# A change to a kernel

A Trainium2 kernel in raw Bass. Each change is traced through the code before it is run; then its result is given, and at the end why.

## The inputs

From the reference program:

~~~python
D_MODEL = 1024
BATCH = 1
SEQ = 512
DEPTH = 2
MEM_LEN = 256
D_FF = ((8 * D_MODEL // 3 + 255) // 256) * 256
D_MIX = D_MODEL
W_A = 3 * D_MIX // 8
W_B = 3 * D_MIX // 8
W_C = D_MIX - W_A - W_B
RG_BLOCK = 64
RG_HEADS = W_A // RG_BLOCK
RG_CONV_K = 4
RG_C = 8.0
GLA_HEADS = 4
GLA_DV = W_B // GLA_HEADS
GLA_DK = GLA_DV // 2
GLA_RANK = 16
GLA_TAU = 16.0
GLA_CHUNK = 64
CONV_K = 31
CONV_GROUPS = 4
XA_HEADS = 4
XA_HEAD_DIM = D_MODEL // XA_HEADS
ALPHA = (2.0 * DEPTH) ** 0.25
BETA = (8.0 * DEPTH) ** -0.25
EPS = 1e-5
SPLIT_SIZES = (W_A, W_A, GLA_HEADS * GLA_DK, GLA_HEADS * GLA_DK, W_B, W_B, GLA_RANK, 2 * W_C)
N_IN_COLS = 2 * W_A + 2 * GLA_HEADS * GLA_DK + 2 * W_B + GLA_RANK + 2 * W_C
kernel_name = "hybrid_rglru_gla_conformer_deepnorm"
~~~

The reference program's inputs, by name, type and shape:

~~~text
x: float32 [1, 512, 1024]
mem: float32 [1, 256, 1024]
ffn1_w_in: float32 [2, 1024, 5632]
ffn1_w_out: float32 [2, 2816, 1024]
ln1_g: float32 [2, 1024]
ln1_b: float32 [2, 1024]
mix_w_in: float32 [2, 1024, 2448]
rg_conv_w: float32 [2, 4, 384]
rg_conv_b: float32 [2, 384]
rg_w_r: float32 [2, 6, 64, 64]
rg_b_r: float32 [2, 384]
rg_w_i: float32 [2, 6, 64, 64]
rg_b_i: float32 [2, 384]
rg_lambda: float32 [2, 384]
gla_w_gate: float32 [2, 16, 192]
gla_b_gate: float32 [2, 192]
gla_norm_g: float32 [2, 96]
cv_dw_w: float32 [2, 31, 256]
cv_dw_b: float32 [2, 256]
cv_gn_g: float32 [2, 256]
cv_gn_b: float32 [2, 256]
mix_w_out: float32 [2, 1024, 1024]
ln2_g: float32 [2, 1024]
ln2_b: float32 [2, 1024]
xa_w_q: float32 [2, 1024, 1024]
xa_w_kv: float32 [2, 1024, 2048]
xa_w_o: float32 [2, 1024, 1024]
ln3_g: float32 [2, 1024]
ln3_b: float32 [2, 1024]
ffn2_w_in: float32 [2, 1024, 5632]
ffn2_w_out: float32 [2, 2816, 1024]
ln4_g: float32 [2, 1024]
ln4_b: float32 [2, 1024]
~~~

## The kernel

This version passes the check below. Parts that the changes do not touch are left out, as marked.

~~~python
import concourse.bass as bass
from concourse import mybir
from contextlib import ExitStack
F32 = mybir.dt.float32
F32R = mybir.dt.float32r
U32 = mybir.dt.uint32
ALU = mybir.AluOpType
ACT = mybir.ActivationFunctionType
AX = mybir.AxisListType
LAYERS = 2
SEQ = 512
D = 1024
# ... lines 13 to 15 left out
KT = D // P
# ... lines 17 to 21 left out
AT, CT = W_A // P, W_C // P
RG_K, CONV_K = 4, 31
# ... lines 24 to 26 left out
DVT = 3
MIXK = AT + HEADS + CT
MIXT = AT + DVT + CT
# ... lines 30 to 33 left out
S_IN = (0, 119)
S_OUT = (44, 163)
S_MIX, S_K, S_MIXOUT, S_V, S_Q, S_AO = 60, 79, 87, 95, 103, 111
# ... lines 37 to 39 left out
def slot_width(s):
    if S_OUT[0] <= s < S_MIX or s >= S_OUT[1]:
        return FT // 2 * P
    if S_MIX + V_SLOT <= s < S_MIX + V_SLOT + 2:
# ... lines 44 to 63 left out
def x_count(layer, n, k, h=0):
# ... lines 65 to 74 left out
V_DB = V_DW + CONV_K * CT
# ... lines 76 to 94 left out
def pieces(s):
    if S_MIXOUT <= s < S_V:
        return 2 + HEADS
    if s - S_MIX == MIX_SLOT["k", 0]:
        return 3
    return HEADS if s - S_MIX in [MIX_SLOT["g", j] for j in range(DVT)] else 1
# ... lines 101 to 116 left out
def hybrid_decoder(nc, x_in, mem_in, consts_in, vecs_in, mats_in, w_in1, w_out1, w_in2, w_out2,
                   w_mix, w_v, w_mixout, w_kv, w_q, w_o, out):
    ctx = ExitStack()
    with ctx:
        def sb(name, shape, dt=F32):
            return ctx.enter_context(nc.sbuf_tensor(name, shape, dt))
        def sem(name):
            return ctx.enter_context(nc.semaphore(name))
        x = sb("x", [P, KT, SEQ])
        act_hi = sb("act_hi", [P, KT, SEQ], F32R)
        act_lo = sb("act_lo", [P, KT, SEQ], F32R)
# ... lines 128 to 138 left out
        norm_gain = sb("norm_gain", [P, DVT])
        lam = sb("lam", [P, 13 * AT])
        with ExitStack() as part:
            h_hi = part.enter_context(nc.sbuf_tensor("h_hi", [P, FT, SEQ], F32R))
            h_lo = part.enter_context(nc.sbuf_tensor("h_lo", [P, FT, SEQ], F32R))
# ... lines 144 to 160 left out
        psum = ctx.enter_context(nc.psum_tensor("psum", [P, 8, SEQ], F32))
# ... lines 162 to 166 left out
        def bank(b, rows=P, cols=SEQ):
# ... lines 168 to 185 left out
        XA_W, U_W = SEQ + RG_K - 1, SEQ + CONV_K - 1
# ... lines 187 to 194 left out
        CC = [tile(18 + t) for t in range(CT)]
        SQ = [u_pad[:, t, 0:SEQ] for t in range(CT)]
# ... lines 197 to 217 left out
        def mixed_tile(k):
            kind, i = MIXED[k]
            return {"r": XC, "c": CC, "h": OO}[kind][i]
# ... lines 221 to 230 left out
        gate_silu = sem("gate_silu")
        h_made = sem("h_made")
        h_split = sem("h_split")
        z_added = sem("z_added")
        z_squared = sem("z_squared")
        z_summed = sem("z_summed")
        stats_ready = sem("stats_ready")
        var_ready = sem("var_ready")
        root_ready = sem("root_ready")
        half_done = sem("half_done")
        mean_squared = sem("mean_squared")
        y_centered = sem("y_centered")
        evac = sem("evac")
        lam_log, lam_q, lam_tanh, lam_ready = (sem("lam_log"), sem("lam_q"), sem("lam_tanh"),
                                               sem("lam_ready"))
        xc_ready = sem("xc_ready")
        rg_gate_ready = sem("rg_gate_ready")
        rg_gate_read = sem("rg_gate_read")
        rg_factors = sem("rg_factors")
        rg_scanned = sem("rg_scanned")
        gla_gate_ready = sem("gla_gate_ready")
        gla_log = sem("gla_log")
        gla_cum = sem("gla_cum")
        gla_exp = sem("gla_exp")
        gla_qk = sem("gla_qk")
        ktok_ready, ktok_read = sem("ktok_ready"), sem("ktok_read")
        u_ready, state_ready = sem("u_ready"), sem("state_ready")
        score_ready, score_masked = sem("score_ready"), sem("score_masked")
        o_ready, o_read = sem("o_ready"), sem("o_read")
        rms_ready, rms_root = sem("rms_ready"), sem("rms_root")
        conv_done = sem("conv_done")
        gn_mean, gn_centered, gn_squared = sem("gn_mean"), sem("gn_centered"), sem("gn_squared")
# ... lines 263 to 268 stand in the diff
        kv_split = sem("kv_split")
        q_hi_made, q_split = sem("q_hi_made"), sem("q_split")
        qk_ready = sem("qk_ready")
        max_ready = sem("max_ready")
        exp_ready = sem("exp_ready")
        probs_ready = sem("probs_ready")
        pT_ready, pT_hi_made, pT_split = sem("pT_ready"), sem("pT_hi_made"), sem("pT_split")
        ctx_ready, ctx_hi_made, ctx_split = sem("ctx_ready"), sem("ctx_hi_made"), sem("ctx_split")
        x_finished = sem("x_finished")
        out_stored = sem("out_stored")
        pool_wait_carrier, dve_wait_carrier = sem("pool_wait_carrier"), sem("dve_wait_carrier")
        block = ctx.enter_context(nc.Block())
        @block.sync
        def _(sp):
            def begin(layer, s):
                n = layer * SLOTS + s
                if n >= RAW:
                    sp.wait_ge(slot_split, n - RAW + 1)
                return raw[:, n % RAW, 0:slot_width(s)], raw_loaded[n % RAW]
            def rows(dram, n):
                return dram[bass.ds(n, 1)].rearrange("a p n -> (a p) n")
            def by_tile(t):
                return t.rearrange("p (k c) -> p k c", c=P)
            def load(dram, layer, s, i, per_layer):
                to, loaded = begin(layer, s)
                sp.dma_start(to, rows(dram, layer * per_layer + i)).then_inc(loaded, 16)
            def stage(dram, layer, s0, n, per_layer=None, first=0):
                for i in range(n):
                    load(dram, layer, s0 + i, first + i, per_layer or n)
            def mix_tile(layer, kind, i):
                return rows(w_mix, layer * len(MIX_TILES) + MIX_AT[kind, i])
            def first_keys(layer, s):
# ... lines 301 to 313 left out
            def mixed_weights(layer, s, m):
# ... lines 315 to 317 left out
                for h in range(HEADS):
                    sp.dma_start(by_tile(to[h * 32:(h + 1) * 32, AT * P:(AT + DVT) * P]),
                                 src[0:DV, (AT + h) * P:(AT + h + 1) * P].rearrange(
                                     "(j i) c -> i j c", j=DVT)).then_inc(loaded, 16)
                sp.dma_start(to[:, (AT + DVT) * P:MIXT * P],
                             src[:, (AT + HEADS) * P:MIXK * P]).then_inc(loaded, 16)
            for layer in range(0, LAYERS):
                stage(w_in1, layer, S_IN[0], 44)
                stage(w_out1, layer, S_OUT[0], 16)
                for s in range(MIX_SLOTS):
                    if V_SLOT <= s < V_SLOT + 2:
                        load(w_v, layer, S_MIX + s, s - V_SLOT, 2)
# ... lines 330 to 334 left out
                    if (kind, i) == ("k", 0):
                        first_keys(layer, S_MIX + s)
                    elif kind == "g":
                        head_gates(layer, S_MIX + s, i)
                    else:
                        load(w_mix, layer, S_MIX + s, MIX_AT[kind, i], len(MIX_TILES))
                stage(w_kv, layer, S_K, 8, 16)
                for m in range(KT):
                    mixed_weights(layer, S_MIXOUT + m, m)
                stage(w_kv, layer, S_V, 8, 16, 8)
                stage(w_q, layer, S_Q, 8)
                stage(w_o, layer, S_AO, 8)
                stage(w_in2, layer, S_IN[1], 44)
# ... lines 348 to 355 left out
        def _(pool):
            def split(layer, s):
                n = layer * SLOTS + s
                pool.wait_ge(w_hi_made, n + 1)
                width = slot_width(s)
                nc.gpsimd.tensor_tensor(w_lo[:, n % SPLIT, 0:width], raw[:, n % RAW, 0:width],
                                        w_hi[:, n % SPLIT, 0:width].bitcast(F32),
                                        ALU.subtract).then_inc(slot_split, 1)
            def split_first_x():
                for k in range(KT):
                    pool.wait_ge(x_hi_made, k + 1)
                    nc.gpsimd.tensor_tensor(act_lo[:, k, :], x[:, k, :],
                                            act_hi[:, k, :].bitcast(F32),
                                            ALU.subtract).then_inc(x_split, 1)
            def split_x(layer, n, h, k):
                cols = HALVES[h]
                pool.wait_ge(x_hi_made, x_count(layer, n, k + 1, h))
                nc.gpsimd.tensor_tensor(act_lo[:, k:k + 2, cols], x[:, k:k + 2, cols],
                                        act_hi[:, k:k + 2, cols].bitcast(F32),
                                        ALU.subtract).then_inc(x_split, 2)
            def after_norm(layer, s, x_layer, n):
                split(layer, s)
                split_x(x_layer, n, 0, 0)
                split(layer, s + 1)
                for h in range(2):
                    for k in range(0 if h else 2, KT, 2):
                        split_x(x_layer, n, h, k)
            def slots(layer, s0, s1):
                for s in range(s0, s1):
                    split(layer, s)
            for layer in range(0, LAYERS):
                if layer == 0:
                    slots(layer, 0, 2)
                    split_first_x()
                else:
# ... lines 391 to 403 stand in the diff
        def _(pe):
            def passes(o, a_hi, a_lo, b_hi, b_lo, start, stop):
                nc.tensor.matmul(o, a_hi, b_hi, start=start, stop=False)
                nc.tensor.matmul(o, a_hi, b_lo, start=False, stop=False)
                return nc.tensor.matmul(o, a_lo, b_hi, start=False, stop=stop)
            def weight(r, u):
                return w_hi[:, r, u * P:(u + 1) * P], w_lo[:, r, u * P:(u + 1) * P]
            def act(k):
                return act_hi[:, k, :], act_lo[:, k, :]
            def hi_ready(layer, s):
                pe.wait_ge(w_hi_made, layer * SLOTS + s + 1)
            def slot_ready(layer, s):
                pe.wait_ge(slot_split, layer * SLOTS + s + 1)
            def tile_of(layer, s, o, operand, n, start=True, stop=True, hi_arrived=None,
                        lo_arrived=None):
                r = ring(layer, s)
                hi_ready(layer, s)
                for k in range(n):
                    hi = weight(r, k)[0]
                    b_hi, b_lo = operand(k)
                    if hi_arrived:
                        hi_arrived(k)
                    nc.tensor.matmul(o, hi, b_hi, start=start and k == 0, stop=False)
                    if lo_arrived:
                        lo_arrived(k)
                    nc.tensor.matmul(o, hi, b_lo, start=False, stop=False)
                slot_ready(layer, s)
                for k in range(n):
                    last = nc.tensor.matmul(o, weight(r, k)[1], operand(k)[0],
                                            start=False, stop=stop and k == n - 1)
                last.then_inc(slot_multiplied, 1)
            def tokens_of(layer, s, n, outs, a_hi, a_lo, width, k0, summed=None):
# ... lines 436 to 452 left out
            def first_pair(layer, s, n, hi_arrived, lo_arrived, act=act):
                slot_ready(layer, s)
                slot_ready(layer, s + 1)
                for k in range(n):
# ... lines 457 to 462 left out
                    lo_arrived(k)
# ... lines 464 to 474 left out
            def first_pair_by_halves(layer, s, x_layer, n):
                def hi_by_hi(g, k, cols, start=False):
                    nc.tensor.matmul(psum[:, g, cols], weight(ring(layer, s + g), k)[0],
                                     act_hi[:, k, cols],
                                     start=start, stop=False)
                def lo_by_hi(g, k, cols):
                    nc.tensor.matmul(psum[:, g, cols], weight(ring(layer, s + g), k)[1],
                                     act_hi[:, k, cols],
                                     start=False, stop=False)
                def hi_by_lo(g, k, cols, stop=False):
                    return nc.tensor.matmul(psum[:, g, cols], weight(ring(layer, s + g), k)[0],
                                            act_lo[:, k, cols],
# ... lines 487 to 567 left out
            def ffn(layer, f, n):
                base = layer * (2 * FT) + f * FT
                def pair(i):
                    s = S_IN[f] + 2 * i
# ... lines 572 to 576 left out
                if f == 0 and layer == 0:
                    first_pair(layer, S_IN[f], KT, *first_x())
                elif f == 0:
                    first_pair_by_halves(layer, S_IN[f], layer - 1, 3)
                else:
                    first_pair_by_halves(layer, S_IN[f], layer, 2)
# ... lines 583 to 633 left out
            def mixer(layer):
                E = layer * EVACS
                def project(kind, i):
# ... lines 637 to 641 left out
                    tile_of(layer, S_MIX + MIX_SLOT[kind, i], bank(MIX_BANK[kind, i]), act, KT)
# ... lines 643 to 658 left out
                def values():
                    pe.wait_ge(rg_gate_read, layer * 6 + 6)
                    pe.wait_ge(gla_exp, layer * 2 + 2)
                    for s in range(2):
                        tokens_of(layer, S_MIX + V_SLOT + s, 4,
                                  [bank(4 + t, P, W_B) for t in range(TT)],
                                  act_hi, act_lo, W_B, s * 4)
# ... lines 666 to 704 left out
                def output(j):
# ... lines 706 to 724 left out
                    last.then_inc(o_ready, 1)
                def mean_squares():
                    pe.wait_ge(block32_set, 1)
                    for j in range(DVT):
                        pe.wait_ge(o_read, layer * DVT + j + 1)
                        last = nc.tensor.matmul(bank(4), block32[:, :], OSQ[j], start=j == 0,
                                                stop=j == DVT - 1)
                    last.then_inc(rms_ready, 1)
                def group_norm(t, source, ready, signal):
                    pe.wait_ge(ready, layer * CT + t + 1)
                    nc.tensor.matmul(bank(CONV_BANK[t]), block64, source[t],
                                     start=True, stop=True).then_inc(signal, 1)
                def memory_key(m):
                    if m == 0:
                        pe.wait_ge(mem_split, layer + 1)
                    if m < 2:
                        pe.wait_ge(evac, E + EV["ya", m + 1])
                    else:
                        pe.wait_ge(kv_read, layer * 12 + m - 1)
                    tile_of(layer, S_K + m, bank((m + 1) % 2, P, MEM),
                            lambda k: (mem_hi[:, k, :], mem_lo[:, k, :]), KT)
                first_pair_by_halves(layer, S_MIX, layer, 0)
                project("xa", 2)
                project("cg", 0)
                pe.wait_ge(vectors_loaded, (layer + 1) * VECTOR_LOADS * 16)
                project("ca", 0)
                recurrent_gates(0)
                recurrent_gates(1)
                project("k", 0)
                recurrent_gates(2)
                project("k", 1)
                linear_gates()
                project("q", 0)
                project("q", 1)
                project("cg", 1)
                project("ca", 1)
                values()
                project("g", 0)
                turned_keys()
                scores(0)
                project("g", 1)
                scores(1)
                update(0)
                update(1)
# ... lines 769 to 796 stand in the diff
                    tokens_of(layer, S_V + 4 * half + s, 2,
# ... lines 798 to 807 stand in the diff
                def q_tile(m):
                    if m >= 2:
                        pe.wait_ge(q_split, layer * KT + m - 1)
                    if m == 0:
                        pe.wait_ge(kv_read, layer * 12 + 11)
                        tile_of(layer, S_Q, bank(0), act, KT, True, True, *x_arrived(layer, 1))
                        return
                    if m == 1:
                        pe.wait_ge(kv_read, layer * 12 + 12)
                    tile_of(layer, S_Q + m, bank(m % 2), act, KT)
                def scores(h):
                    pe.wait_ge(kv_split, layer * 2 + 2)
                    pe.wait_ge(q_split, layer * KT + 2 * h + 2)
                    if h >= 1:
                        pe.wait_ge(exp_ready, layer * XH + h)
                    for t in range(TT):
                        o = psum[:, 2 + t // 2, t % 2 * MEM:(t % 2 + 1) * MEM]
                        cols = slice(t * P, (t + 1) * P)
                        for u in range(2):
                            k = 2 * h + u
                            last = passes(o, q_hi[:, k, cols], q_lo[:, k, cols],
                                          kT_hi[:, k, :], kT_lo[:, k, :], u == 0, u == 1)
                    last.then_inc(qk_ready, 1)
                def turn(h):
                    pe.wait_ge(probs_ready, layer * XH + h + 1)
                    if h >= 1:
                        pe.wait_ge(pT_split, layer * XH + h)
                    for t in range(TT):
                        for m in range(2):
                            last = nc.tensor.transpose(psum[:, 4 + m, t * P:(t + 1) * P],
                                                       probs[:, h % 2, t, m * P:(m + 1) * P], ident)
                    last.then_inc(pT_ready, 1)
# ... lines 840 to 903 left out
        def _(act):
# ... lines 905 to 921 left out
            def step(layer, s):
                w_hi_of(layer * SLOTS + s + SPLIT)
            w_hi_of(0)
            w_hi_of(1)
            for k in range(KT):
                act.wait_ge(x_loaded[k // 2], 16)
                A(act_hi[:, k, :], x[:, k, :], ACT.Copy).then_inc(x_hi_made, 1)
# ... lines 929 to 948 left out
            def scaled(layer, n, k):
                affine(layer, n, k, slice(0, SEQ))
                act.drain()
                A(act_hi[:, k, :], x[:, k, :], ACT.Copy).then_inc(x_hi_made, 1)
            def scaled_pair(layer, n, h, k):
# ... lines 954 to 960 left out
                A(act_hi[:, k:k + 2, cols], x[:, k:k + 2, cols], ACT.Copy).then_inc(x_hi_made, 2)
# ... lines 962 to 976 left out
            def ffn(layer, f, n):
                base = layer * (2 * FT) + f * FT
                s0 = layer * SLOTS + S_IN[f]
# ... lines 980 to 1011 left out
            def mixer(layer):
                def read(kind, i):
                    step(layer, S_MIX + MIX_SLOT[kind, i])
# ... lines 1015 to 1025 left out
                def square_o(j):
                    act.wait_ge(o_ready, layer * DVT + j + 1)
                    A(OSQ[j], bank(5 + j), ACT.Square).then_inc(o_read, 1)
# ... lines 1029 to 1033 left out
                def group_square(t):
                    act.wait_ge(gn_centered, layer * CT + t + 1)
                    A(SQ[t], CC[t], ACT.Square).then_inc(gn_squared, 1)
                def group_root(t):
                    act.wait_ge(gn_var, layer * CT + t + 1)
                    A(SQ[t], bank(CONV_BANK[t]), ACT.Abs_reciprocal_sqrt, bias=small[:, 47:48])
                    act.drain()
                    A(GN_ROOT2[t], SQ[t], ACT.Square).then_inc(gn_root, 1)
                def group_silu(t):
                    act.wait_ge(gn_scaled, layer * CT + t + 1)
                    A(CC[t], CC[t], ACT.Silu, scale=vec(V_GG + t), bias=vec(V_GB + t))
                def memory_key(m):
                    step(layer, S_K + m)
                    A(k_st[:, m, :], bank((m + 1) % 2, P, MEM), ACT.Copy).then_inc(kv_read, 1)
                def hi(k):
                    kind, i = MIXED[k]
                    if kind == "r":
                        act.wait_ge(rg_mixed, layer * AT + i + 1)
                    if kind == "h":
                        act.wait_ge(head_mixed, layer * DVT + i + 1)
                    A(act_hi[:, k, :], mixed_tile(k), ACT.Copy).then_inc(mixed_hi, 1)
                for t in range(AT):
                    A(xa_pad[:, t, RG_K - 1:], read("xa", t), ACT.Copy).then_inc(evac, 1)
                A(CC[0], read("cg", 0), ACT.Sigmoid).then_inc(evac, 1)
                step(layer, S_MIX + MIX_SLOT["ca", 0])
# ... lines 1059 to 1071 left out
                    A(CU[g], bank(6 + g), ACT.Abs, bias=vec(V_BG + g))
                    A(bank(6 + g), bank(6 + g), ACT.Identity, bias=vec(V_BG + g))
                act.drain()
                for g in range(2):
                    A(CU[g], CU[g], ACT.Exp, scale=-1.0)
                act.drain()
                for g in range(2):
                    A(CU[g], CU[g], ACT.Ln, bias=1.0).then_inc(gla_log, 1)
                A(QQ[0], read("q", 0), ACT.Copy).then_inc(evac, 1)
                for t in range(AT):
                    A(RR[t], TH[t], ACT.Sqrt).then_inc(rg_factors, 1)
                for g in range(2):
                    act.wait_ge(gla_cum, layer * 2 + g + 1)
                    A(EB[g], bank(6 + g), ACT.Exp, scale=1 / 16)
                    A(KI[g], bank(6 + g), ACT.Exp, scale=-1 / 16)
                    if g:
                        A(QQ[1], read("q", 1), ACT.Copy).then_inc(evac, 1)
                    A(GP[g], GP[g], ACT.Exp, scale=1 / 16).then_inc(gla_exp, 1)
                A(CC[1], read("cg", 1), ACT.Sigmoid).then_inc(evac, 1)
                step(layer, S_MIX + MIX_SLOT["ca", 1])
                for s in range(2):
                    step(layer, S_MIX + V_SLOT + s)
                for t in range(TT):
                    A(v_tok[:, t, :], bank(4 + t, P, W_B), ACT.Copy).then_inc(evac, 1)
                A(GG[0], read("g", 0), ACT.Silu).then_inc(evac, 1)
                act.wait_ge(ktok_ready, layer + 1)
                A(k_tok[:, :, :].rearrange("p t e -> p (t e)"),
                  psum[:, 6:8, :].rearrange("p b s -> p (b s)"), ACT.Copy).then_inc(ktok_read, 1)
                A(GG[1], read("g", 1), ACT.Silu).then_inc(evac, 1)
                act.wait_ge(gla_qk, layer * 2 + 2)
                A(GG[2], read("g", 2), ACT.Silu).then_inc(evac, 1)
                act.wait_ge(score_ready, layer * 2 + 2)
# ... lines 1104 to 1154 stand in the diff
                A(v_st[:, 1, SEQ:], bank(V_BANK[1] + 1), ACT.Copy).then_inc(kv_read, 1)
                act.wait_ge(kv_split, layer * 2 + 2)
                def q_tile(m):
                    step(layer, S_Q + m)
                    A(q_hi[:, m, :], bank(m % 2), ACT.Copy).then_inc(q_hi_made, 1)
                def exps(h):
                    act.wait_ge(max_ready, layer * XH + h + 1)
                    if h >= 2:
                        act.wait_ge(pT_ready, layer * XH + h - 1)
                    for t in range(TT):
                        last = A(probs[:, h % 2, t, :],
                                 psum[:, 2 + t // 2, t % 2 * MEM:(t % 2 + 1) * MEM],
                                 ACT.Exp, scale=XSCALE,
                                 bias=small[:, 24 + h % 2 * 4 + t:25 + h % 2 * 4 + t],
                                 accum_out=small[:, 32 + h % 2 * 4 + t:33 + h % 2 * 4 + t])
                    last.then_inc(exp_ready, 1)
                def turned(h):
                    act.wait_ge(pT_ready, layer * XH + h + 1)
                    if h >= 1:
                        act.wait_ge(ctx_ready, layer * KT + 2 * h)
                    A(pT_hi[:, :, :], psum[:, 4:6, :], ACT.Copy).then_inc(pT_hi_made, 1)
                def context(h):
                    for e in range(2):
                        act.wait_ge(ctx_ready, layer * KT + 2 * h + e + 1)
                        A(q_hi[:, 2 * h + e, :], bank(6 + e), ACT.Copy).then_inc(ctx_hi_made, 1)
                for m in range(3):
                    q_tile(m)
                for h in range(XH - 1):
                    exps(h)
                    if h >= 1:
                        context(h - 1)
                    q_tile(2 * h + 3)
# ... lines 1187 to 1194 left out
                for m in range(KT - 2):
                    step(layer, S_AO + m)
# ... lines 1197 to 1202 left out
                scaled_by_halves(layer, 2, layer * SLOTS + S_IN[1], square_b)
            for layer in range(0, LAYERS):
# ... lines 1205 to 1214 left out
                for h in range(HEADS):
                    act.dma_start(norm_gain[h * 32:(h + 1) * 32, :].rearrange("i (j n) -> i j n", n=1),
                                  gain.rearrange("(j i) n -> i j n", j=DVT),
# ... lines 1218 to 1224 left out
        def _(dve):
# ... lines 1226 to 1257 left out
            def variance(layer, n, h, eps):
                v = var[:, tokens_in(n, h)]
                V.tensor_tensor(v, square_mean_of(n, h), v, ALU.subtract)
# ... lines 1261 to 1270 left out
            def norm(layer, n, eps):
                def centered(k):
                    V.tensor_tensor(x[:, k, :], x[:, k, :], mean_of(n, 0), ALU.subtract)
                dve.wait_ge(mean_squared, group(layer, n, 0))
                for k in range(2):
                    centered(k)
                variance(layer, n, 0, eps)
                for k in range(2, KT // 2):
                    centered(k)
                scale(layer, n, 0)
                for k in range(KT):
                    if k >= KT // 2:
                        centered(k)
# ... lines 1284 to 1286 left out
            def centered_pair(n, h, k):
                cols = HALVES[h]
                m = mean_of(n, h).rearrange("p (a s) -> p a s", a=1).to_broadcast([P, 2, HALF])
                V.tensor_tensor(x[:, k:k + 2, cols], x[:, k:k + 2, cols], m, ALU.subtract)
# ... lines 1291 to 1310 left out
            def ffn(layer, f, n):
                base = layer * (2 * FT) + f * FT
                for i in range(FT):
                    h, hi, lo = work[:, 2 + i % 2, :], h_hi[:, i, :], h_lo[:, i, :]
                    done(layer, S_IN[f] + 2 * i + 1)
# ... lines 1316 to 1319 left out
                    V.tensor_copy(hi, h)
                    dve.drain()
                    V.tensor_tensor(lo, h, hi.bitcast(F32), ALU.subtract).then_inc(h_split, 1)
# ... lines 1323 to 1332 left out
            def decay_rates(layer):
# ... lines 1334 to 1345 left out
                V.tensor_tensor(l(8), l(6), l(3), ALU.subtract)
# ... lines 1347 to 1358 left out
            def mixer(layer):
# ... lines 1360 to 1374 left out
                def gated_input(t):
                    done(layer, S_MIX + MIX_SLOT["ca", t])
                    dve.wait_ge(evac, E + EV["cg", t])
                    V.tensor_tensor(u_pad[:, t, CONV_K - 1:], CC[t], bank(CONV_BANK[t]), ALU.mult)
                def taps(t, j0, j1):
                    total = bank(CONV_BANK[t])
                    for j in range(j0, j1):
                        dve.drain()
                        w = vec(V_DW + j * CT + t)
                        if j == 0:
                            V.tensor_scalar(total, u_pad[:, t, 0:SEQ], w, vec(V_DB + t),
                                            ALU.mult, ALU.add)
                        elif j < CONV_K - 1:
                            V.scalar_tensor_tensor(total, u_pad[:, t, j:j + SEQ], w, total,
                                                   ALU.mult, ALU.add)
                        else:
                            V.scalar_tensor_tensor(CC[t], u_pad[:, t, j:j + SEQ], w, total,
                                                   ALU.mult, ALU.add).then_inc(conv_done, 1)
# ... lines 1393 to 1403 left out
                def decays(g):
                    b = bank(6 + g)
                    dve.wait_ge(gla_log, layer * 2 + g + 1)
                    V.scalar_tensor_tensor(b, b, 0.0, CU[g], ALU.min, ALU.subtract)
                    dve.drain()
                    V.tensor_tensor_scan(b, not_start, b, 0.0, ALU.mult, ALU.add)
                    dve.drain()
                    c = b.rearrange("p (n c) -> p n c", c=CHUNK)
                    end = ends[:, g * NCHUNK:(g + 1) * NCHUNK].rearrange("p (n c) -> p n c", c=1)
                    V.tensor_copy(end, c[:, :, CHUNK - 1:CHUNK])
                    dve.drain()
                    V.tensor_tensor(GP[g].rearrange("p (n c) -> p n c", c=CHUNK),
                                    end.to_broadcast([P, NCHUNK, CHUNK]), c,
                                    ALU.subtract).then_inc(gla_cum, 1)
                def decayed(g):
                    dve.wait_ge(gla_exp, layer * 2 + g + 1)
                    V.scalar_tensor_tensor(QQ[g], QQ[g], DK ** -0.5, EB[g], ALU.mult, ALU.mult)
                    V.tensor_tensor(KI[g], KK[g], KI[g], ALU.mult)
                    V.tensor_tensor(GP[g], KK[g], GP[g], ALU.mult).then_inc(gla_qk, 1)
                def next_state(n):
                    dve.drain()
                    dve.wait_ge(u_ready, layer * (NCHUNK - 1) + n + 1)
                    for g in range(2):
                        u = psum[:, U_BANK[n % 4], g * DV:(g + 1) * DV]
                        if n == 0:
                            last = V.tensor_copy(state[:, 0, g, :], u)
                        else:
                            e = (n + 1) * CHUNK - 1
                            last = V.scalar_tensor_tensor(state[:, n, g, :], state[:, n - 1, g, :],
                                                          EB[g][:, e:e + 1], u, ALU.mult, ALU.add)
                    last.then_inc(state_ready, 1)
                def mask(g):
                    dve.wait_ge(score_ready, layer * 2 + g + 1)
                    m = score_mask.rearrange("p (a c) -> p a c", a=1).to_broadcast([P, 2 * TT, P])
                    V.copy_predicated(SCORES[g].rearrange("p (t c) -> p t c", c=P), m,
                                      psum[:, 4:6, :].rearrange("p b (t c) -> p (b t) c", c=P)
# ... lines 1440 to 1446 stand in the diff
                    b = bank(4)
                    dve.wait_ge(rms_root, layer + 1)
                    V.scalar_tensor_tensor(b, b, EPS, RS2, ALU.add, ALU.mult)
                    dve.drain()
                    V.scalar_tensor_tensor(b, b, -3.0, RS, ALU.add, ALU.mult)
                    dve.drain()
                    for j in range(DVT):
                        V.scalar_tensor_tensor(OO[j], OO[j], -0.5, b, ALU.mult,
                                               ALU.mult).then_inc(head_mixed, 1)
                def split_memory():
                    dve.wait_ge(mem_hi_made, layer + 1)
                    V.tensor_tensor(mem_lo, mem_raw, mem_hi.bitcast(F32),
                                    ALU.subtract).then_inc(mem_split, 1)
                def recurrent(t):
                    dve.wait_ge(evac, E + EV["ya", t])
                    V.tensor_tensor(XC[t], XC[t], YA[t], ALU.mult).then_inc(rg_mixed, 1)
                def centered(t):
                    dve.wait_ge(gn_mean, layer * CT + t + 1)
                    V.tensor_tensor(CC[t], CC[t], bank(CONV_BANK[t]), ALU.subtract).then_inc(
                        gn_centered, 1)
                def grouped(t):
                    b = bank(CONV_BANK[t])
                    dve.wait_ge(gn_root, layer * CT + t + 1)
                    V.scalar_tensor_tensor(b, b, EPS, GN_ROOT2[t], ALU.add, ALU.mult)
                    dve.drain()
                    V.scalar_tensor_tensor(b, b, -3.0, SQ[t], ALU.add, ALU.mult)
                    dve.drain()
                    V.scalar_tensor_tensor(CC[t], CC[t], -0.5, b, ALU.mult, ALU.mult).then_inc(
                        gn_scaled, 1)
                dve.wait_ge(vectors_loaded, (layer + 1) * VECTOR_LOADS * 16)
                V.memset(xa_pad[:, :, 0:RG_K - 1], 0.0)
                V.memset(u_pad[:, :, 0:CONV_K - 1], 0.0)
                V.memset(SCORES[0], 0.0)
                V.memset(SCORES[1], 0.0)
                for t in range(AT):
                    short_conv(t)
                gated_input(0)
                taps(0, 0, 24)
                for g in range(2):
                    decays(g)
                scanned(0)
                for g in range(2):
                    decayed(g)
                for t in range(1, AT):
# ... lines 1491 to 1518 stand in the diff
                                    ALU.subtract).then_inc(kv_split, 1)
                residual(layer, 1, S_MIXOUT, 1, ALPHA, {3: keys_hi, 5: keys_lo})
            def attention(layer):
                norm(layer, 1, EPS)
                for k in range(KT):
                    dve.wait_ge(x_hi_made, x_count(layer, 1, k))
                    V.tensor_tensor(act_lo[:, k, :], x[:, k, :], act_hi[:, k, :].bitcast(F32),
                                    ALU.subtract).then_inc(x_split, 1)
                dve.wait_ge(kv_read, layer * 12 + 12)
                V.tensor_copy(v_hi, v_st)
                dve.drain()
                V.tensor_tensor(v_lo, v_st, v_hi.bitcast(F32), ALU.subtract).then_inc(kv_split, 1)
                def q_tile(m):
                    dve.wait_ge(q_hi_made, layer * KT + m + 1)
                    V.tensor_tensor(q_lo[:, m, :], bank(m % 2), q_hi[:, m, :].bitcast(F32),
                                    ALU.subtract).then_inc(q_split, 1)
                def softmax(h):
                    dve.wait_ge(qk_ready, layer * XH + h + 1)
                    c = 24 + h % 2 * 4
                    V.reduce_max(small[:, 40:44], psum[:, 2:4, :].rearrange(
                        "p a (t m) -> p (a t) m", m=MEM), AX.X)
                    dve.drain()
                    V.tensor_scalar(small[:, c:c + 4], small[:, 40:44], -XSCALE, None,
                                    ALU.mult).then_inc(max_ready, 1)
                    c = 32 + h % 2 * 4
                    dve.wait_ge(exp_ready, layer * XH + h + 1)
                    V.reciprocal(small[:, c:c + 4], small[:, c:c + 4])
                    dve.drain()
                    for t in range(TT):
                        last = V.tensor_scalar(probs[:, h % 2, t, :], probs[:, h % 2, t, :],
                                               small[:, c + t:c + t + 1], None, ALU.mult)
                    last.then_inc(probs_ready, 1)
                def turned(h):
                    dve.wait_ge(pT_hi_made, layer * XH + h + 1)
                    V.tensor_tensor(pT_lo[:, :, :], psum[:, 4:6, :], pT_hi[:, :, :].bitcast(F32),
                                    ALU.subtract).then_inc(pT_split, 1)
                def context(h):
                    for e in range(2):
                        dve.wait_ge(ctx_hi_made, layer * KT + 2 * h + e + 1)
                        V.tensor_tensor(q_lo[:, 2 * h + e, :], bank(6 + e),
                                        q_hi[:, 2 * h + e, :].bitcast(F32),
                                        ALU.subtract).then_inc(ctx_split, 1)
# ... lines 1561 to 1588 left out
def kernel(**inputs):
# ... lines 1590 to 1645 left out
    for j in range(CONV_K):
# ... lines 1647 to 1684 left out
~~~

## The check

Each version is built for the chip and then run in the instruction-level simulator with its race detector on. The run must end, and the outputs must be finite and agree with the reference within bounds. A version can fail by a data race, a semaphore race, a deadlock, NaN or inf, wrong values, a read of memory that it has not written, or a refusal by the build. The simulator fills memory that was never written with NaN and refuses most reads of bytes that still belong to an earlier tile. The race detector takes semaphore waits and drains, with what follows from them, as order. Queue order serves between TensorE's matmuls and transposes, except in the row-tile case below; on another engine it does not order a compute instruction's write after an earlier compute instruction's read, whatever the distance. It also counts as data races, when nothing orders them, two engines on one PSUM bank and 32-partition quadrant, reads included; two matmuls from different row tiles of one tiling mode into one bank and quadrant; and two Pool instructions in which different Q7 cores both read or both write the same 16 partitions, the cores being counted from each operand's start partition. A wait on an engine's compute instruction covers its earlier compute instructions. Most reads of SBUF or PSUM bytes last written under another tensor's name are refused, padding included.

## Change 1, to the kernel above

~~~diff
--- before.py
+++ after.py
@@ -263,6 +263,7 @@
         gn_var, gn_root, gn_scaled = sem("gn_var"), sem("gn_root"), sem("gn_scaled")
         rg_mixed, head_mixed = sem("rg_mixed"), sem("head_mixed")
         mixed_hi, mixed_split = sem("mixed_hi"), sem("mixed_split")
+        mixed_lo_made = sem("mixed_lo_made")
         mem_hi_made, mem_split = sem("mem_hi_made"), sem("mem_split")
         kv_read = sem("kv_read")
         v_summed = sem("v_summed")
@@ -391,13 +392,14 @@
                     after_norm(layer, 0, layer - 1, 3)
                 slots(layer, 2, S_MIX)
                 after_norm(layer, S_MIX, layer, 0)
-                slots(layer, S_MIX + 2, S_MIXOUT + 1)
-                for k in range(MIXT):
+                slots(layer, S_MIX + 2, S_K + 2)
+                for k in range(AT):
+                    split(layer, S_K + 2 + k)
                     pool.wait_ge(mixed_hi, layer * MIXT + k + 1)
                     nc.gpsimd.tensor_tensor(act_lo[:, k, :], mixed_tile(k),
                                             act_hi[:, k, :].bitcast(F32),
                                             ALU.subtract).then_inc(mixed_split, 1)
-                slots(layer, S_MIXOUT + 1, S_IN[1])
+                slots(layer, S_K + 2 + AT, S_IN[1])
                 after_norm(layer, S_IN[1], layer, 2)
                 slots(layer, S_IN[1] + 2, SLOTS)
         @block.tensor
@@ -769,28 +771,29 @@
                 project("g", 2)
                 for n in range(2, NCHUNK - 1):
                     update(n)
+                group_norm(0, CC, conv_done, gn_mean)
                 project("ya", 0)
                 for j in range(DVT):
                     output(j)
+                group_norm(0, SQ, gn_squared, gn_var)
                 project("ya", 1)
                 mean_squares()
                 project("ya", 2)
                 memory_key(0)
-                group_norm(0, CC, conv_done, gn_mean)
+                group_norm(1, CC, conv_done, gn_mean)
                 memory_key(1)
-                memory_key(2)
-                group_norm(0, SQ, gn_squared, gn_var)
-                memory_key(3)
-                group_norm(1, CC, conv_done, gn_mean)
-                memory_key(4)
-                memory_key(5)
                 group_norm(1, SQ, gn_squared, gn_var)
-                memory_key(6)
-                memory_key(7)
+                for m in range(2, KT):
+                    memory_key(m)
+                def mixed_lo(k):
+                    if k < AT:
+                        pe.wait_ge(mixed_split, layer * AT + k + 1)
+                    else:
+                        pe.wait_ge(mixed_lo_made, layer * (MIXT - AT) + k - AT + 1)
                 pe.wait_ge(kv_read, layer * 12 + 8)
                 tile_of(layer, S_MIXOUT, bank(0), act, MIXT,
                         hi_arrived=lambda k: pe.wait_ge(mixed_hi, layer * MIXT + k + 1),
-                        lo_arrived=lambda k: pe.wait_ge(mixed_split, layer * MIXT + k + 1))
+                        lo_arrived=mixed_lo)
                 out_rest(layer, S_MIXOUT, 1, MIXT, act, 1, KT)
             def attention(layer):
                 def memory_values(half, s):
@@ -798,10 +801,11 @@
                               [bank(V_BANK[half] + m) for m in range(2)],
                               mem_hi, mem_lo, SEQ, s * 2, v_summed if s == 3 else None)
                 memory_values(0, 0)
+                memory_values(0, 1)
                 stats_first(layer, 1, 0)
                 stats_rest(layer, 1, 0)
-                for s in range(1, 4):
-                    memory_values(0, s)
+                memory_values(0, 2)
+                memory_values(0, 3)
                 pe.wait_ge(z_added, z_count(layer, 1, KT - 1))
                 for s in range(4):
                     memory_values(1, s)
@@ -1104,51 +1108,52 @@
                 act.wait_ge(mem_loaded, layer * 16 + 16)
                 A(mem_hi, mem_raw, ACT.Copy).then_inc(mem_hi_made, 1)
                 act.wait_ge(rg_scanned, layer * AT + AT)
+                group_square(0)
                 gelu(0)
                 for j in range(DVT):
                     square_o(j)
                 gelu(1)
+                group_root(0)
                 head_root()
                 gelu(2)
                 memory_key(0)
-                group_square(0)
+                hi(0)
+                group_square(1)
                 memory_key(1)
-                for k in range(3):
-                    hi(k)
+                hi(1)
+                hi(2)
                 memory_key(2)
-                group_root(0)
-                for k in range(3, 6):
-                    hi(k)
+                hi(3)
+                group_root(1)
                 memory_key(3)
-                group_square(1)
+                hi(4)
+                hi(5)
                 memory_key(4)
-                memory_key(5)
-                group_root(1)
-                memory_key(6)
                 group_silu(0)
                 group_silu(1)
                 act.drain()
-                memory_key(7)
+                memory_key(5)
                 hi(6)
                 hi(7)
+                memory_key(6)
+                memory_key(7)
                 root_table()
                 for m in range(KT):
                     step(layer, S_MIXOUT + m)
                     square(layer, 1, m, m, slice(0, SEQ))
             def attention(layer):
                 step(layer, S_V)
+                step(layer, S_V + 1)
                 square_of_mean(layer, 1, 0)
                 root(layer, 1, 0)
-                step(layer, S_V + 1)
                 for k in range(KT):
+                    if k in (0, 1, 3, 5):
+                        step(layer, S_V + 2 + (k + 1) // 2)
                     scaled(layer, 1, k)
-                    if k in (1, 3, 5):
-                        step(layer, S_V + 2 + k // 2)
-                    if k == 3:
+                    if k == 4:
                         for m in range(2):
                             A(v_st[:, m, 0:SEQ], bank(V_BANK[0] + m), ACT.Copy).then_inc(kv_read, 1)
-                for s in range(5, 7):
-                    step(layer, S_V + s)
+                step(layer, S_V + 6)
                 act.wait_ge(v_summed, layer * 2 + 2)
                 A(v_st[:, 0, SEQ:], bank(V_BANK[1]), ACT.Copy).then_inc(kv_read, 1)
                 step(layer, S_V + 7)
@@ -1440,7 +1445,7 @@
                                       ).then_inc(score_masked, 1)
                 def gated_head(j):
                     dve.wait_ge(evac, E + EV["g", j])
-                    dve.wait_ge(o_ready, layer * DVT + j + 1)
+                    dve.wait_ge(o_read, layer * DVT + j + 1)
                     V.scalar_tensor_tensor(OO[j], bank(5 + j), norm_gain[:, j:j + 1], GG[j], ALU.mult,
                                            ALU.mult)
                 def normed_heads():
@@ -1491,28 +1496,31 @@
                     scanned(t)
                 taps(0, 24, CONV_K)
                 gated_input(1)
-                taps(1, 0, 8)
+                taps(1, 0, 4)
                 mask(0)
                 mask(1)
-                split_memory()
-                taps(1, 8, 12)
                 for n in range(NCHUNK - 1):
                     next_state(n)
-                taps(1, 12, 21)
+                centered(0)
+                taps(1, 4, 12)
+                split_memory()
+                taps(1, 12, CONV_K)
                 recurrent(0)
-                centered(0)
                 for j in range(DVT):
                     gated_head(j)
                 recurrent(1)
+                centered(1)
                 normed_heads()
-                taps(1, 21, CONV_K)
+                grouped(0)
                 recurrent(2)
-                centered(1)
-                grouped(0)
                 grouped(1)
+                for k in range(AT, MIXT):
+                    dve.wait_ge(mixed_hi, layer * MIXT + k + 1)
+                    V.tensor_tensor(act_lo[:, k, :], mixed_tile(k), act_hi[:, k, :].bitcast(F32),
+                                    ALU.subtract).then_inc(mixed_lo_made, 1)
                 def keys_hi():
                     dve.wait_ge(kv_read, layer * 12 + 8)
-                    dve.wait_ge(mixed_split, layer * MIXT + MIXT)
+                    dve.wait_ge(mixed_split, layer * AT + AT)
                     V.tensor_copy(kT_hi, k_st)
                 def keys_lo():
                     V.tensor_tensor(kT_lo, k_st, kT_hi.bitcast(F32),
~~~

### Trace

1. Hunks in order.
- H1: new semaphore `mixed_lo_made`.
- H2 (Pool): the `act_lo` split shrinks to k<AT, interleaved with `split(S_K+2+k)`; slot ranges change.
- H3 (PE mixer): the `group_norm` calls move earlier (banks `CONV_BANK`); `mixed_lo` waits on two semaphores.
- H4 (PE attention): `memory_values(0,1)` moves before the stats.
- H5 (ACT mixer): `group_square`, `group_root`, `hi`, `memory_key` reordered.
- H6 (ACT attention): `step` calls move earlier; the `v_st` copy moves to k==4.
- H7 (DVE): `gated_head` waits `o_read` instead of `o_ready` (banks 5..7).
- H8 (DVE): taps, `centered`, `grouped` reordered; new `act_lo` loop for k=3..7; `keys_hi` count changed.

2. Constants and slot counts. AT=3, DVT=3, CT=2, MIXT=8, S_K=79, S_MIXOUT=87. Pool splits 62..80, then 81, 82, 83 in the loop, then `slots(84, 119)`. Each slot is split once and in order. `mixed_split` gains 3 per layer and PE waits layer·3+1..3. `mixed_lo_made` gains 5 per layer, and for k=3..7 PE waits layer·5+1..5. The counts agree.

3. How far ACT runs ahead. `step(s)` calls `w_hi_of(s+SPLIT)`, and the prologue calls `w_hi_of(0)` and `w_hi_of(1)`, so SPLIT=2. ACT's `memory_key(m)` reads a bank straight after `step` with no other wait. `step(s)` therefore has to wait for the multiplication of slot s; the body of `w_hi_of` is left out.

4. Can Pool's interleave lock up? `split(81)` needs `w_hi_made`≥82, made in `step(79)`, ACT `memory_key(0)`. Pool then waits for `hi(0)`, which is ACT's next call and needs only `rg_mixed` 1. `split(82)` needs ACT `memory_key(1)`; `hi(1)` follows. `split(83)` needs ACT `memory_key(2)`, which needs PE slot 81, already split; `hi(2)` precedes it. `split(84)` needs ACT `memory_key(3)`. No cycle runs through Pool.

5. PE, ACT and DVE chain, in order.
- PE `group_norm(0,CC)` needs `conv_done` 1, from `taps(0,24,31)`, early on DVE. It follows update(6); DVE `centered(0)` follows the seven `next_state` calls.
- ACT `group_square(0)` waits `gn_centered` 1. It comes after `mem_hi`, which `split_memory` needs later. `rg_scanned` comes from `scanned`, before the taps.
- `gelu(0)` needs `project("ya",0)`, which follows `group_norm(0,CC)`. The `output(j)` calls follow the states. `square_o` gives `o_read`, and `gated_head` waits on it.
- `group_norm(0,SQ)` needs `gn_squared` 1, made before `gelu(0)`.
- DVE `centered(1)` waits `gn_mean` 2, from PE `group_norm(1,CC)`, after PE `memory_key(0)`. That needs `mem_split` (earlier on DVE), `evac` ya 1 (`gelu(1)`), and ya 2 projected. `conv_done` 2 comes from `taps(1,12,31)`, before `recurrent(0)`. None of these needs DVE beyond `centered(1)`.
- ACT `group_square(1)` follows `hi(0)`. PE `memory_key(1)` needs `gelu(2)` and slot 80, whose split precedes Pool's loop. `group_norm(1,SQ)` then proceeds.
- ACT `hi(2)` needs `recurrent(2)`, behind `normed_heads` (`rms_root`) and `grouped(0)` (`gn_root` 1); both are made earlier on ACT.
- `group_root(1)` releases `grouped(1)`, which releases `group_silu(1)`.
- `hi(6)` and `hi(7)` stand behind `group_silu(1)`, `act.drain()` and `memory_key(5)`, and have no wait of their own.
The chain completes on both layers, since all counts scale with `layer`.

6. Banks 5..7. In the old order, `square_o` and `gated_head` both waited on `o_ready`, and both read `bank(5+j)`. The Trainium skill, "PSUM — Partial Sum Buffer", states that ScalarE and VectorE reads of one bank and quadrant collide. Previously `recurrent(0)` and `centered(0)` stood before `gated_head`. Now `wait_ge(o_read, layer*DVT+j+1)` puts the ACT read before the DVE read, and it implies `o_ready`.

7. `CONV_BANK[0]`. The last tap reads it and increments `conv_done`; PE writes the mean; `centered(0)` reads it. `gn_centered` → `gn_squared` → PE writes the variance. `gn_var` → `group_root` reads; `gn_root` → `grouped(0)` writes. Every hand-over has a wait. Bank 1 of the pair runs the same chain through counts 2. Printed users take banks 0/1 (keys), 4 (rms) and 5..7 (outputs). `CONV_BANK`, `U_BANK` and the ya banks are left out. `taps(1)` already occupied `CONV_BANK[1]` over this period.

8. `SQ[t] = u_pad[:, t, 0:SEQ]`. ACT overwrites what `taps(t)` read. The last tap precedes `centered(t)` on DVE, and its `gn_centered` increment covers the earlier instructions. `group_root` overwrites SQ after PE read it, ordered by `gn_var`.

9. `GN_ROOT2[t]` is now written before `head_root` and while `gated_head` and `normed_heads` may still be pending. Would it alias GG, OSQ, RS or RS2? Its definition is left out. The DVE order puts `grouped(0)` after `normed_heads`, and an alias cannot be excluded or shown from the printed lines.

10. `hi(k)`. `hi(0)` reads XC[0] after `rg_mixed`. It overwrites `act_hi[:,0]`, last read by `project("ya",2)`; ACT has passed `gelu(2)` and `step(79)`, which follow that projection. `hi(6)` and `hi(7)` read CC after `group_silu` and `act.drain()`. `hi(3..5)` wait `head_mixed`. `mixed_hi` still increments in k order 0..7.

11. The new DVE loop. It writes `act_lo[:,k]` as F32R from SBUF; the attention loop uses the identical operand form on DVE. It reads `mixed_tile(k)` after `mixed_hi`≥k+1. That wait orders it after DVE's own writes of OO and CC, because `hi` followed `head_mixed` and `gn_scaled`, and after PE's earlier reads of `act_lo`. Its neighbours are `grouped(1)`, which writes CC[1], read only at k=7 under the count 8, and `residual`.

12. The removed Pool work. `keys_hi` formerly waited for all eight splits, which suggests `kT_hi` shares bytes with the mixed tiles. Now Pool's three reads are covered by `mixed_split`≥layer·3+3. The other five reads are on DVE itself, and queue order there does not order a write after a read. Is there another path? `keys_hi` runs at index 3 of `residual`. Each `z` addition needs its slot multiplied, and slot 87 waited `mixed_lo_made` up to layer·5+5. That gives DVE loop → PE → DVE. The body of `residual` is left out, so its exact wait is not quoted. ACT's reads by `hi` are covered by `kv_read` 8, which now comes after `hi(7)`.

13. Attention. PE runs slots 95 and 96, then the stats; ACT runs steps 95 and 96, then `square_of_mean`. In the loop, k=0,1,3,5 gives S_V+2, +3, +4, +5, then +6 and +7: all in order, none repeated. `step(97)` needs PE (0,2), whose `w_hi` came from `step(95)`. `step(99)` at k=3 needs `z_added`, which precedes the stats. The `v_st` copy at k==4 follows `step(98)` and `step(99)`, so half 0 is fully summed. The `kv_read` total stays 12. `V_BANK` and the stats banks are left out; (0,0) already wrote both V banks before the stats.

14. Weighing. No printed line yields a deadlock, a miscount or an unordered access. The riskiest accesses are the earlier `GN_ROOT2` write, which depends on unprinted aliasing, and the DVE read of `bank(5+j)`, closed by `dve.wait_ge(o_read, layer * DVT + j + 1)`. The forecast is a pass; a data race through buffer aliasing is the main residual risk.

Verdict before the run: it passes the check (chance of passing: 66 in 100).

### Result

The version passed the check. It also gave the right result on a Trainium2 chip.

## Why change 1 passed

A near version failed with a data race:

~~~text
PsumBankConflict: PSUM bank conflict (core 0): DVE READ(psum) and the earlier Activation READ(psum) both use PSUM bank 5, partitions 0-31, and nothing orders them: the earlier instruction is Activation instruction #218 and engine DVE is only synchronized with Activation instructions through #217.
Prior Instruction I-14091 : ACT Activation wait:S[o_ready]>=1 out=[dt.float32@tmp_set+12352:[[22528, 128], [1, 512]]] in=[dt.float32@psum_set+2560:[[4096, 128], [1, 512]], 0, 1, 0] func=ActivationFunctionType.Square  update:S[o_read]++1
[cut]
~~~

From that version to this one:

~~~diff
--- before.py
+++ after.py
@@ -1446,5 +1446,5 @@
                 def gated_head(j):
                     dve.wait_ge(evac, E + EV["g", j])
-                    dve.wait_ge(o_ready, layer * DVT + j + 1)
+                    dve.wait_ge(o_read, layer * DVT + j + 1)
                     V.scalar_tensor_tensor(OO[j], bank(5 + j), norm_gain[:, j:j + 1], GG[j], ALU.mult,
                                            ALU.mult)
~~~

The exposed place is `bank(5 + j)`, read by ScalarE in `square_o(j)` and by VectorE in `gated_head(j)`. The rule comes from the Trainium skill, "PSUM — Partial Sum Buffer": two engines on one bank and quadrant collide, reads against reads included. The message agrees.

In the original kernel both readers waited on `o_ready` and neither waited on the other; `centered(0)` protected them. It stood before `gated_head` and waited on `gn_mean`. TensorE raised that in `group_norm(0, CC, conv_done, gn_mean)` after `mean_squares()`, which had waited on all three `o_read` counts. The change moves that `group_norm` ahead of `output(j)`, so the chain is gone.

The near version kept `o_ready`. Its message names the Square with `wait:S[o_ready]>=1` and `update:S[o_read]++1`, reading `psum_set+2560` (5 × 512, bank 5) as Activation instruction #218, while DVE is synchronized only through #217. That is likely `gelu(0)`, the call before `square_o(0)`, reached through the `evac` wait in `recurrent(0)`. The DVE reader is cut off; it is likely `gated_head(0)`.

`dve.wait_ge(o_read, layer * DVT + j + 1)` closes this. It waits for the Square to complete, and it implies `o_ready` because `square_o` waited on it. This version also ran correctly on the chip. The near version on the chip: not run.

The trace in hindsight. Step 6 decided it: it named the two readers of banks 5..7 and the `o_read` wait. It did not spell out the lost chain `o_read` → `mean_squares()` → `gn_mean` → `centered(0)`.

Step 9 is false in "`GN_ROOT2[t]` is now written before `head_root`": that holds for t=0 alone; `group_root(1)` comes after `head_root()`. Step 5 is too broad in "before the taps": `taps(0, 0, 24)` stands before `scanned(0)` on VectorE, and only the later taps follow the scans; nothing in the verdict depends on it.

Step 3 inferred SPLIT=2 and the wait inside `w_hi_of`, and steps 4, 10 and 13 rest on that. Steps 7, 9, 12 and 13 rested on left-out lines: `CONV_BANK`, the `GN_ROOT2` definition, `residual`, `V_BANK`. The pass settles those doubts for the checker: no race from `GN_ROOT2`, `kT_hi` or the banks was reported.

To carry over. When a reorder moves a wait or its producer earlier, list the PSUM banks that ScalarE and VectorE both read and check whether the old order came only through that wait. Two readers that both wait on the matmul's semaphore are not ordered against each other.
